# A change to a kernel

A Trainium2 kernel in raw Bass. Each change is traced through the code before it is run; then its result is given, and at the end why.

## The inputs

From the reference program:

~~~python
D_MODEL = 2048
BATCH = 1
SEQ = 512
DEPTH = 1
HEAD_DIM = 64
N_Q_HEADS = 16
N_KV_HEADS = 2
GROUP = N_Q_HEADS // N_KV_HEADS
WINDOW = 128
BLOCK = 128
ROT_DIM = HEAD_DIM // 4
ROPE_THETA = 500000.0
Q_W = N_Q_HEADS * HEAD_DIM
KV_W = N_KV_HEADS * HEAD_DIM
SSM_W = D_MODEL // 2
SSM_GC = 16
SSM_G = SSM_W // SSM_GC
SSM_P = 64
D_FF = 4 * D_MODEL
MIX_W = Q_W + SSM_W
IN_W = Q_W + 2 * KV_W + SSM_W + 2 * D_MODEL
EPS = 1e-6
kernel_name = "hybrid_swa_sink_s5_gated_block"
_drawn_inputs = setup_inputs
def setup_inputs(seed: int = 0) -> dict:
    key = jax.random.key(seed)
    ks = jax.random.split(key, 24)
    f32 = jnp.float32
    nrm = lambda k, shp, s: jax.random.normal(k, shp, f32) * s
    x = jax.random.normal(ks[0], (BATCH, SEQ, D_MODEL), f32)
    gain = lambda k: 1.0 + nrm(k, (DEPTH, D_MODEL), 0.02)
    n_idx = jnp.arange(SSM_P, dtype=f32)
    lam_re = -0.5 + nrm(ks[9], (DEPTH, SSM_G, SSM_P), 0.01)
    lam_im = jnp.pi * n_idx[None, None, :] + nrm(ks[10], (DEPTH, SSM_G, SSM_P), 0.01)
    log_dt = jax.random.uniform(ks[11], (DEPTH, SSM_G), f32, math.log(1e-3), math.log(1e-1))
    return {
        "x": x,
        "norm_mix_pre": gain(ks[1]),
        "norm_mix_post": gain(ks[2]),
        "norm_mlp_pre": gain(ks[3]),
        "norm_mlp_post": gain(ks[4]),
        "w_in": nrm(ks[5], (DEPTH, D_MODEL, IN_W), D_MODEL ** -0.5),
        "sinks": nrm(ks[6], (DEPTH, N_Q_HEADS), 0.5),
        "lam_re": lam_re,
        "lam_im": lam_im,
        "log_dt": log_dt,
        "b_re": nrm(ks[12], (DEPTH, SSM_G, SSM_P, SSM_GC), (2 * SSM_GC) ** -0.5),
        "b_im": nrm(ks[13], (DEPTH, SSM_G, SSM_P, SSM_GC), (2 * SSM_GC) ** -0.5),
        "c_re": nrm(ks[14], (DEPTH, SSM_G, SSM_GC, SSM_P), (2 * SSM_P) ** -0.5),
        "c_im": nrm(ks[15], (DEPTH, SSM_G, SSM_GC, SSM_P), (2 * SSM_P) ** -0.5),
        "d_skip": nrm(ks[16], (DEPTH, SSM_G, SSM_GC), 1.0),
        "w_glu": nrm(ks[17], (DEPTH, SSM_W, 2 * SSM_W), SSM_W ** -0.5),
        "w_branch": nrm(ks[18], (DEPTH, MIX_W, D_MODEL), (MIX_W // 2) ** -0.5),
        "w_out": nrm(ks[19], (DEPTH, D_MODEL, D_MODEL), D_MODEL ** -0.5),
        "w_up": nrm(ks[20], (DEPTH, D_MODEL, D_FF), D_MODEL ** -0.5),
        "w_down": nrm(ks[21], (DEPTH, D_FF, D_MODEL), D_FF ** -0.5),
    }
def setup_inputs(seed=0):
    import zlib
    import numpy as np
    out = dict(_drawn_inputs(seed))
    spreads = {}
    factors = {'norm_mix_pre': 2.876,
     'norm_mix_post': 3.72,
     'norm_mlp_pre': 14.307,
     'norm_mlp_post': 52.522,
     'sinks': 6.081,
     'lam_re': 200.0,
     'lam_im': 38.0,
     'log_dt': 39.944,
     'b_re': 52.896,
     'b_im': 52.96,
     'c_re': 52.76,
     'c_im': 53.168}
    for name, (base, spread) in spreads.items():
        noise = np.random.default_rng([zlib.crc32(name.encode()), seed]).standard_normal(out[name].shape)
        drawn = base * np.exp(spread * noise) if base else spread * noise
        out[name] = __import__('jax').numpy.asarray(drawn.astype(out[name].dtype))
    for name, factor in factors.items():
        out[name] = (out[name] * factor).astype(out[name].dtype)
    return out
~~~

## The kernel

This version passes the check below. Parts that the changes do not touch are left out, as marked.

~~~python
from contextlib import ExitStack
import numpy as np
import concourse.bass as bass
from concourse import mybir
F32 = mybir.dt.float32
F32R = mybir.dt.float32r
I32 = mybir.dt.int32
ALU = mybir.AluOpType
ACT = mybir.ActivationFunctionType
AX = mybir.AxisListType.X
P = 128
T = 512
D = 2048
FF = 4 * D
HEAD = 64
N_Q, N_KV = 16, 2
SSM_W, SSM_G, SSM_C, SSM_S = 1024, 64, 16, 64
ROT, THETA = 16, 500000.0
EPS = 1e-6
KT = D // P
CT = SSM_W // P
ST = SSM_G * SSM_S // P
NW = SSM_S * CT
RING = 4
EJ = 8
QC = T // 2
LC = QC // 2
N_SSM0, SSM_PER = 37, 7
NPOW = 9
TT_N = T // P
U_Q, U_U, U_GATE = 0, 20, 36
U_GLU, U_BR, U_OUT, U_UP = 100, 116, 148, 180
N_GROUP = FF // 512
N_UNIT = U_UP + 8 * N_GROUP
# ... lines 35 to 40 stand in the diff
WIN = 192
LOG2E = 1.4426950408889634
LN2_HI, LN2_LO = 0.693359375, -2.12194440e-4
MAGIC = 12582912.0
EXP_COEF = [1 / 5040., 1 / 720., 1 / 120., 1 / 24., 1 / 6., 0.5, 1.0]
TWO_PI = (6.28125, 0.00193500518798828125, 3.0199159819e-7)
PI_SAFE = 3.1415925
class Count:
    def __init__(self, sem):
        self.sem, self.n, self.turn, self.per = sem, 0, None, 0
    def value(self):
        return self.n if self.turn is None else self.turn * self.per + self.n
    def enter(self, turn, first, per):
        self.turn, self.per, self.at = turn, per, self.n
        self.n -= first * per
    def leave(self, first, end):
        done = self.n + first * self.per - self.at
        assert done == self.per, f"{self.sem}: {done} a turn, {self.per} given"
        self.n = self.at + (end - first) * self.per
        self.turn, self.per = None, 0
# ... lines 61 to 66 stand in the diff
    base = (nc.sbuf_base + 31) // 32 * 32
    def at(name, shape, kib, dt=F32):
        return nc.alloc_sbuf_tensor_at(name, [P] + shape, dt, offset=base + int(kib * 1024))
    RAW = at("w_raw", [RING, 4, 256], 0)
    WH = at("w_hi", [RING, 4, 256], 16, F32R)
    WL = at("w_lo", [RING, 4, 256], 32, F32R)
    HH = at("h_hi", [KT, T], 48, F32R)
    HL = at("h_lo", [KT, T], 80, F32R)
    YH = at("y_hi", [CT, T], 144, F32R)
    YL = at("y_lo", [CT, T], 160, F32R)
    OSH = at("o_ssm_hi", [CT, T], 80, F32R)
    OSL = at("o_ssm_lo", [CT, T], 96, F32R)
    ML = at("m_lo", [KT, T], 144, F32R)
    XT = at("x", [KT, T], 112)
    U = at("u", [CT, T], 112)
    Q = at("q", [8, T], 128)
    MH = at("m_hi", [KT, T], 112, F32R)
    NPB = 12
    PB = at("probs", [NPB, 2, 256], 144)
    PTB = at("probs_t", [2, 2, 4, P], 168)
    ROPE = at("rope", [2, T], 168)
    KV = at("kv_raw", [2, T], 172)
# ... lines 89 to 107 left out
    CST = [at(f"c_stage{k}", [2, 4, 2, 32], kib) for k, kib in enumerate((188.75, 202.5))]
    E = [at(f"rotation{k}", [4, 2, LC], kib) for k, kib in enumerate((191, 170.125))]
    PT = [at("rotation_tmp0", [2 * T // 2], 202.5), at("rotation_tmp1", [T], 164.125)]
    UHL = at("u_hi_lo", [2, T], 174.125, F32R)
    V = at("states", [2, 4, 2, QC + 2], 144)
    M0 = at("prod_cos", [2, QC], 160.125)
    M1 = at("prod_sin", [2, QC], 162.125)
    GS = at("gate_stage", [2, T], 178.125)
    BW = [at(f"b_weights{k}", [2, 2, 2, P], kib) for k, kib in enumerate((195, 166.125))]
    OAH = at("o_attn_hi", [CT, T], 48, F32R)
    OAL = at("o_attn_lo", [CT, T], 64, F32R)
    SG = at("glu_gate", [T], 176)
    OT = at("glu_out", [T], 178)
    GA = at("gate_attn", [2, T], 180)
    GB = at("gate_ssm", [2, T], 184)
    TA = at("branch_attn", [2, T], 188)
    TB = at("branch_sum", [2, T], 192)
    Z = at("mixed", [TT_N, D], 80)
    HL2 = at("h2_lo", [2, KT, 2 * P], 80, F32R)
    HH2 = at("h2_hi", [2, KT, 2 * P], 48, F32R)
    HH2F = at("x1_squares_unused", [D], 152)
    JUNK = at("squares_unused", [TT_N, T], 72)
# ... lines 130 to 135 stand in the diff
    WHD = [at(f"wd_hi{k}", [4, T], kib, F32R) for k, kib in enumerate((16, 24, 64))]
    WLD = [at(f"wd_lo{k}", [4, T], kib, F32R) for k, kib in enumerate((32, 40, 191))]
    ACC = at("mlp_acc", [2, 7, 2, T], 48)
    AF = [at(f"a_first_group{k}", [4, 2, 256], kib) for k, kib in enumerate((112, 120, 128, 136, 168, 104))]
    AS = [at(f"a_second_group{k}", [3, 2, 256], kib) for k, kib in enumerate((144, 150, 156, 162, 176, 182))]
    PLAIN = [at(f"wd_plain{k}", [4, T], kib) for k, kib in enumerate((128, 136, 168, 104))]
    X1F = [at(f"x1_back{t}", [D], kib) for t, kib in enumerate((144, 152, 160, 176))]
    G3 = at("gain_row_last", [D], 0)
    JUNK2 = at("final_squares_unused", [2, T], 8)
    DG = at("rstd_diagonal", [TT_N, P], 192)
    RSTD = at("rstd", [T], 199)
    IDENT = at("ident", [P], 201)
    ONES = at("ones", [P], 202)
    RSTD2 = at("rstd_mlp", [T], 202.5)
    G1C = at("gain_row", [T], 204.5)
    SSQ = at("row_square_sums", [TT_N, 4], 206.5)
    ROW = at("row_scalars", [8, TT_N], 206.5625)
    PW = at("powers", [NPOW, 2, ST], 204.5)
    MAG = at("decay_squared", [ST], 206.75)
    GAIN = at("gain", [4, KT], 206.875)
    COLS = at("cols", [32], 207.125)
    CY = at("carry", [6, 4], 207.25)
# ... lines 158 to 164 left out
    with ExitStack() as ctx:
        main = ctx.enter_context(nc.psum_tensor("main", [P, 4, T], F32))
        side = ctx.enter_context(nc.psum_tensor("side", [P, 4, T], F32))
        def sem(name):
            return ctx.enter_context(nc.semaphore(name))
        raw_landed = [sem(f"raw_landed{s}") for s in range(RING)]
        hi_ready, lo_ready, unit_done = sem("hi_ready"), sem("lo_ready"), sem("unit_done")
# ... lines 172 to 193 left out
            sem("bu_done"), sem("bu_read"), sem("state_ready"),
            sem("c_done"), sem("y_read"), sem("y_ready"))
        c_landed, bs_landed, gate_ready, gate_stored = (
            [sem("c_landed0"), sem("c_landed1")], sem("bs_landed"), sem("gate_ready"), sem("gate_stored"))
        rot_ready, pool_step, start_ready = sem("rot_ready"), sem("pool_step"), sem("start_ready")
        coef_ready, coef_turned, rows_ready, coef_stored, coef_landed = (
            sem("coef_ready"), sem("coef_turned"), sem("rows_ready"), sem("coef_stored"), sem("coef_landed"))
        ca_ready, bst_ready, cb_done, cbt_ready = (
            sem("ca_ready"), sem("bst_ready"), sem("cb_done"), sem("cbt_ready"))
        yh_ready, yl_ready, oah_ready, oal_ready = (
            sem("yh_ready"), sem("yl_ready"), sem("oah_ready"), sem("oal_ready"))
        sig_ready, osh_ready, osl_ready = sem("sig_ready"), sem("osh_ready"), sem("osl_ready")
        ga_landed, gb_landed, br_ready, mh_ready, ml_ready = (
            sem("ga_landed"), sem("gb_landed"), sem("br_ready"), sem("mh_ready"), sem("ml_ready"))
        sq_ready, row_done, row_std, x1_ready, x1_stored = (
            sem("sq_ready"), sem("row_done"), sem("row_std"), sem("x1_ready"), [sem(f"x1_stored{t}") for t in range(TT_N)])
        xr_landed, g1_landed, g3_landed = (
            [sem(f"xr_landed{t}") for t in range(TT_N)], sem("g1_landed"), sem("g3_landed"))
        turned, h2h_ready, h2l_ready, row_mixed = (
            sem("turned"), sem("h2h_ready"), sem("h2l_ready"), sem("row_mixed"))
        x1sq_ready, diag_ready, spread_done, rstd2_ready = (
            sem("x1sq_ready"), sem("diag_ready"), sem("spread_done"), sem("rstd2_ready"))
# ... lines 216 to 224 stand in the diff
        x1_back, out_ready, out_stored = sem("x1_back"), sem("out_ready"), sem("out_stored")
        dve_step = sem("dve_step")
        def x1_count(t, k):
            whole = t + 1 if t % 2 == 0 else t + k // 4 + 1
            return whole + 3 * (t // 2)
        def out_banks(i):
            return main if i % 2 else side
        S11, S12, S21, S22, S4, S5, S7 = range(7)
        FIRST = ((0, 3, S21), (1, 2, S5), (2, 1, S22), (3, 0, S12))
        SECOND = ((0, 2, S4), (1, 1, S7), (2, 0, S11))
        def is_first(s):
            return PASSES[s // PER][2]
        def column_of(s):
            return PASSES[s // PER][1]
        def pair_of(s):
            return PASSES[s // PER][0] * PER + s % PER
        def products_of(s):
            return FIRST if is_first(s) else SECOND
        def opens(s):
            p = s // PER
            return p == 0 or PASSES[p - 1][1:] != PASSES[p][1:]
        def closes(s):
            p = s // PER
            return s % PER == PER - 1 and (p + 1 == len(PASSES) or PASSES[p + 1][1:] != PASSES[p][1:])
        first_at, n_done, n_closed = [], [], 0
        for s in range(N_SET):
            first_at.append(n_closed)
            n_done.append(2 * sum(not closes(x) for x in range(s)))
            n_closed += len(products_of(s)) if closes(s) else 0
        N_PROD, N_DONE = n_closed, 2 * sum(not closes(x) for x in range(N_SET))
        def first_product(s):
            return first_at[s]
        def is_fresh(s):
            return PASSES.index(next(p for p in PASSES if p[1:] == PASSES[s // PER][1:])) in (s // PER, s // PER - 1) and s < 5 * PER
# ... lines 259 to 265 stand in the diff
        raw_sets = [s for s in range(N_SET) if is_first(s) or not is_early(s)]
        def third_of(s):
            return seconds.index(s)
        def raw_of(s):
            return raw_sets.index(s)
        def used(s, half):
            if s >= N_SET:
                return wd_done, N_DONE + 2 * (s - N_SET) + half + 1
            if closes(s):
                return prod_done, first_product(s) + (2 if half == 0 else len(products_of(s)))
            return wd_done, n_done[s] + half + 1
        def weights_of(s):
            return slice(0, 3) if is_first(s) else slice(1, 4)
        def set_buffer(s):
            return (s % 2, s % 2, s % 2, s % 2, 2, 0)[max(0, s - N_SET + 2)] if s >= N_SET else s % 2
        def pair_sums(s):
            raw = RAWD[raw_of(s) % 3]
            return TS[s % 2], raw, raw[:, slice(1, 3) if is_first(s) else slice(0, 2)]
        def set_part(s, half):
            if s >= N_SET:
                return PLAIN[s - N_SET][:, 2 * half:2 * half + 2]
            if half == (1 if is_first(s) else 0):
                return TS[s % 2][:]
            return RAWD[raw_of(s) % 3][:, 1:3] if is_first(s) else T3[third_of(s) % 2][:].unsqueeze(1)
        def part_ops(s, half):
            return slice(2 * half, 2 * half + (1 if half and s < N_SET and not is_first(s) else 2))
# ... lines 292 to 316 left out
        def _(sp):
            for h, landed in enumerate((first_raw, raw_landed[0])):
                sp.dma_start(RAW[:, 0, 2 * h:2 * h + 2],
                             wstream[0].rearrange("p (k m) -> p k m", k=4)[:, 2 * h:2 * h + 2]).then_inc(landed, 16)
            for k in (2, 3):
                sp.dma_start(XT[:, k], xT[k]).then_inc(x_first[k], 16)
            for n in range(1, RING):
                if n >= 2:
                    sp.wait_ge(*x_pair(n))
                sp.dma_start(RAW[:, n], wstream[n].rearrange("p (k m) -> p k m", k=4)).then_inc(raw_landed[n], 16)
            with sp.Fori(1, N_UNIT // RING) as i:
                for s in range(RING):
                    sp.wait_ge(lo_ready, (i - 1) * RING + s + 1)
                    sp.dma_start(RAW[:, s], wstream[i * RING + s].rearrange("p (k m) -> p k m", k=4)
                                 ).then_inc(raw_landed[s], 16)
            for n, s in enumerate(raw_sets):
                if n == 0:
                    sp.wait_ge(lo_ready, N_UNIT - 4)
                elif n < 3:
                    sp.wait_ge(lo_ready, N_UNIT - 3 + n)
                else:
                    x = raw_sets[n - 3]
                    if not is_early(x):
                        sp.wait_ge(wd_sum, summed.index(x) + 1)
                    if is_first(x):
                        sp.wait_ge(wd_lo, 2 * x + 1)
                    else:
                        sp.wait_ge(wd_third, thirds.index(x) + 1)
                if n == PER:
                    sp.wait_ge(a_stored, 16 * N_PAIR)
                    sp.wait_ge(unit_done, N_UNIT)
                    for kk in (4, 5):
                        sp.dma_start(AF[kk][:], a_dram[kk][:, 0:4]).then_inc(ax_landed[kk], 16)
                if n == PER + 3:
                    for kk in (4, 5):
                        sp.dma_start(AS[kk][:], a_dram[kk][:, 4:7]).then_inc(ay_landed[kk], 16)
                r, w = slice(1 if is_early(s) else 0, 3), weights_of(s)
                sp.dma_start(RAWD[n % 3][:, r], wdown[column_of(s), pair_of(s)][:, w.start + r.start:w.stop]
# ... lines 355 to 361 stand in the diff
                sp.dma_start(X1F[t][:], x1_dram[t]).then_inc(x1_back, 16)
            n = 0
            for t, parts in enumerate((1, 1, 1, 2)):
                for cb in range(2):
                    x = (first_rows, scaled_rows)[cb](t)
                    for c in range(parts):
                        n += 1
                        sp.wait_ge(out_ready, n)
                        r = slice(c * (2 // parts), (c + 1) * (2 // parts))
                        sp.dma_start(out[t][:, cb * 1024 + r.start * T:cb * 1024 + r.stop * T].rearrange("p (n c) -> p n c", c=T),
                                     x[:, r]).then_inc(out_stored, 16)
            sp.wait_ge(out_stored, 16 * n)
        @block.gpsimd
        def _(pool):
            nc.gpsimd.memset(ONES[:], 1.0).then_inc(ones_set, 1)
            for k in range(3):
                pool.dma_start(tmp[k][:], params[k]).then_inc(par_landed, 16)
            for r in range(2, KT // 2):
                if r < 5:
                    pool.wait_ge(x_first[r - 1], 16)
                else:
                    pool.wait_ge(*x_pair(r - 3))
# ... lines 384 to 396 left out
            for q in range(4):
                for g in range(2):
                    r = 32 * q + 16 * g
                    pool.dma_start(CW[r:r + 16].rearrange("p k (c s) -> p k c s", c=CT),
                                   coef_dram[:, :, q, g].unsqueeze(0).to_broadcast([16, 4, CT, SSM_S])
# ... lines 402 to 407 left out
            ptt = nc.gpsimd.tensor_tensor
            def rotation(c):
# ... lines 410 to 414 left out
                while n < LC:
                    k = n.bit_length()
                    pr, pi = (PW[:, k, x, tiles].unsqueeze(2).unsqueeze(3).to_broadcast([P, 4, 2, n]) for x in range(2))
                    by_sin = PT[min(c, 1)][:, 0:8 * n].rearrange("p (q r j) -> p q r j", q=4, r=2)
                    ptt(rot[:, :, :, n:2 * n], rot[:, :, :, 0:n], pr, ALU.mult)
                    plink(ptt(by_sin, rot[:, :, :, 0:n], pi, ALU.mult))
                    ptt(rot[:, :, 0, n:2 * n], rot[:, :, 0, n:2 * n], by_sin[:, :, 1], ALU.subtract)
                    ins = ptt(rot[:, :, 1, n:2 * n], rot[:, :, 1, n:2 * n], by_sin[:, :, 0], ALU.add)
# ... lines 423 to 437 left out
            def coef(k, c, width):
                x = AST[:, k, 4 * c:4 * c + 4]
                if width == 1:
                    return x.unsqueeze(2).to_broadcast([P, 4, 32])
                return x.unsqueeze(2).unsqueeze(3).to_broadcast([P, 4, 2, 32])
            def c_by_a(c):
# ... lines 444 to 446 left out
                ptt(ca, raw, coef(2, c, 2), ALU.mult)
                plink(ptt(t, raw, coef(3, c, 2), ALU.mult))
                ptt(ca[:, :, 0], ca[:, :, 0], t[:, :, 1], ALU.subtract)
                ptt(ca[:, :, 1], ca[:, :, 1], t[:, :, 0], ALU.add).then_inc(ca_ready, 1)
                pool.wait_ge(ca_ready, c + 1)
            def b_by_state(c):
# ... lines 453 to 456 left out
                ptt(BS[:, :, 0], BSR[:, :, 0], coef(0, c, 1), ALU.mult)
                ptt(BS[:, :, 1], BSR[:, :, 1], coef(4, c, 1), ALU.mult)
                plink(ptt(t, BSR[:], coef(1, c, 2), ALU.mult))
                ptt(BS[:, :, 0], BS[:, :, 0], t[:, :, 1], ALU.subtract)
                ptt(BS[:, :, 1], BS[:, :, 1], t[:, :, 0], ALU.subtract).then_inc(bst_ready, 1)
# ... lines 462 to 487 left out
            def load_gain(b):
                pool.dma_start(G1C[:], gain_rows[0:1, b * T:b * T + T].to_broadcast([P, T])).then_inc(g1_landed, 16)
            def load_x(t):
                pool.dma_start(XR[t][:], x_rows[t]).then_inc(xr_landed[t], 16)
            load_gain(0)
            for t in range(3):
                load_x(t)
            for b in range(1, 4):
                pool.wait_ge(bank_read, B_OUT + b)
                load_gain(b)
            pool.wait_ge(unit_done, U_OUT + 28)
            load_x(3)
            def block_sums(k):
                pool.wait_ge(a_ready, k + 1)
                ptt(OPS[:, 4:6], OPS[:, 1:3], OPS[:, 0:1].to_broadcast([P, 2, 256]), ALU.subtract)
                ptt(OPS[:, 6], OPS[:, 1], OPS[:, 3], ALU.subtract)
                ptt(OPS[:, 7:9], OPS[:, 0:3:2], OPS[:, 3:4].to_broadcast([P, 2, 256]), ALU.subtract).then_inc(sums_ready, 1)
            def store_blocks(k, n):
                pool.wait_ge(ops_lo, k + 1)
                pool.dma_start(a_dram[k][:, 0:n], STG[:, 0:n].bitcast(F32)).then_inc(a_stored, 16)
            def third_sum(s):
                n = third_of(s)
                raw = RAWD[raw_of(s) % 3]
                pool.wait_ge(wd_landed[raw_of(s) % 3], 16 * (raw_of(s) // 3 + 1))
# ... lines 512 to 517 stand in the diff
                x = ACC[:, 0, i]
# ... lines 519 to 529 stand in the diff
        @block.scalar
        def _(act):
            def hi(n, s, turns):
                act.wait_ge(raw_landed[s], turns * 16 + 16)
                if not isinstance(n, int) or n >= RING:
                    act.wait_ge(unit_done, n - (RING - 1))
                nc.scalar.activation(WH[:, s], RAW[:, s], ACT.Copy).then_inc(hi_ready, 1)
            def unit(n0, j, i=0, per=0):
                hi(i * per + (n0 + j), (n0 + j) % RING, i * (per // RING) + (n0 + j) // RING)
            act.dma_start(GAIN[:], gains.rearrange("p (a k) -> p a k", a=4)).then_inc(small_landed, 16)
            for k in range(2):
                act.dma_start(XT[:, k], xT[k]).then_inc(x_first[k], 16)
            def h_hi(ks):
                for k in ks:
                    if k < 4:
                        act.wait_ge(x_first[k], 16)
                    elif k % 2 == 0:
                        act.wait_ge(*x_pair(k // 2))
                    nc.scalar.activation(HH[:, k], XT[:, k], ACT.Copy, scale=GAIN[:, 0, k:k + 1]).then_inc(xh_ready, 1)
            def x_square(n):
                if n >= 2:
                    act.wait_ge(xsum_step, 1)
                nc.scalar.activation(SQX[:, n % 2], XT[:, 4 * n:4 * n + 4], ACT.Square).then_inc(xsq_ready, 1)
# ... lines 553 to 556 left out
            act.wait_ge(raw_landed[0], 16)
# ... lines 558 to 809 left out
            def plain_hi(k):
                act.wait_ge(a_ready, k + 1)
                if k >= 1:
                    act.wait_ge(a_stored, 16 * k)
                if k < N_PAIR - 2:
                    nc.scalar.activation(STG[:, 0:7:6, 0], OPS[:, 0:4:3], ACT.Copy).then_inc(ops_hi, 1)
                else:
                    nc.scalar.activation(STG[:, 0:4, 0], OPS[:, 0:4], ACT.Copy).then_inc(ops_hi, 1)
            def sums_hi(k):
                if k < N_PAIR - 2:
                    act.wait_ge(sums_ready, k + 1)
                    nc.scalar.activation(STG[:, 1:6, 0], OPS[:, 4:9], ACT.Copy).then_inc(ops_hi, 1)
            def load_first(k):
                act.wait_ge(a_stored, 16 * (k + 1))
                act.dma_start(AF[k % PER][:], a_dram[k][:, 0:4]).then_inc(ax_landed[k % PER], 16)
            def load_second(k):
                act.wait_ge(a_stored, 16 * (k + 1))
                act.dma_start(AS[k % PER][:], a_dram[k][:, 4:7]).then_inc(ay_landed[k % PER], 16)
            plain_hi(0)
            for h in range(1, N_GROUP):
                for j in range(8):
                    unit(U_UP + 8 * h, j)
                    if h == 1 and j == 0:
                        sums_hi(0)
                    if j in (1, 5):
# ... lines 835 to 841 stand in the diff
                if s < 2:
                    act.wait_ge(unit_done, N_UNIT - 3 + 2 * s + half)
                elif s == N_SET + 2:
                    act.wait_ge(block_ready, 8)
                elif s == N_SET + 3:
                    act.wait_ge(*used(N_SET, half))
# ... lines 848 to 858 stand in the diff
            down_hi(0, 0)
            down_hi(0, 1)
            down_hi(1, 0)
            down_hi(1, 1)
            plain_hi(N_PAIR - 1)
            def first_copy(s, j):
                k = first_product(s) + j
                act.wait_ge(prod_done, k + 1)
                nc.scalar.activation(ACC[:, column_of(s), products_of(s)[j][2]], prod_banks(k), ACT.Copy
                                     ).then_inc(prod_read, 1)
            for s in range(N_SET + 2):
                n = len(products_of(s)) if s < N_SET and closes(s) and is_fresh(s) else 0
                for half, js in enumerate((range(0, min(2, n)), range(2, n))):
                    for j in js:
                        first_copy(s, j)
                    down_hi(s + 2, half)
                if s < N_SET and s // (2 * PER) % 2 == 1:
                    k = (s // (4 * PER) + 1) * PER + s % PER
                    if is_first(s) and k < N_PAIR:
                        load_first(k)
                    elif not is_first(s) and k < N_PAIR - 2:
                        load_second(k)
# ... lines 881 to 907 left out
        def _(v):
# ... lines 909 to 917 left out
            def lo(n, s):
                v.wait_ge(hi_ready, n + 1)
                tt(WL[:, s], RAW[:, s], WH[:, s].bitcast(F32), ALU.subtract).then_inc(lo_ready, 1)
            def unit(n0, j, i=0, per=0):
                lo(i * per + (n0 + j), (n0 + j) % RING)
            def pair(b):
                return main[:, 2 * (b % 2):2 * (b % 2) + 2]
            def both(ap):
                return ap.unsqueeze(1).to_broadcast([P, 2, T])
            def h_lo(ks):
                for k in ks:
                    v.wait_ge(xh_ready, k + 1)
                    stt(out=HL[:, k], in0=XT[:, k], scalar=GAIN[:, 0, k:k + 1],
                        in1=HH[:, k].bitcast(F32), op0=ALU.mult, op1=ALU.subtract).then_inc(xl_ready, 1)
# ... lines 932 to 983 left out
            def coefficients_end():
# ... lines 985 to 990 left out
                link(tt(A[10], A[10], A[9], ALU.subtract))
# ... lines 992 to 999 left out
            def b_bar():
# ... lines 1001 to 1008 left out
                link(tt(br, br, t1, ALU.subtract))
                link(tt(bi, bi, cr, ALU.mult))
                link_to(tt(bi, bi, t2, ALU.add), bb_ready, 1)
            def b_even():
# ... lines 1013 to 1020 left out
                tt(er, er, t1, ALU.subtract)
                link_to(tt(ei, ei, t2, ALU.add), b1_ready, 1)
            def powers(part):
                t1, t2 = A[8], A[9]
                for k in range(1, 5) if part == 1 else range(5, NPOW):
# ... lines 1026 to 1028 left out
                    tt(PW[:, k, 0], t1, t2, ALU.subtract)
                    link(stt(out=PW[:, k, 1], in0=c_, scalar=2.0, in1=s_, op0=ALU.mult, op1=ALU.mult))
            def rotation_start(part):
# ... lines 1032 to 1034 left out
                for k in (0, 1) if part == 0 else range(2, EJ.bit_length() - 1):
# ... lines 1036 to 1039 left out
                    pr = PW[:, k + 1, 0].unsqueeze(2).to_broadcast([P, ST, n])
                    pi = PW[:, k + 1, 1].unsqueeze(2).to_broadcast([P, ST, n])
                    tt(t1, er, pr, ALU.mult)
                    link(tt(t2, ei, pi, ALU.mult))
                    link(tt(E0[:, :, 0, n:2 * n], t1, t2, ALU.subtract))
# ... lines 1045 to 1077 left out
            def mask_scores(a):
# ... lines 1079 to 1083 left out
                mask = mask.unsqueeze(1).to_broadcast([P, 2, r.stop - r.start])
                return stt(out=probs(a % NPB, a // 4), in0=side[:, 0:2, r],
                           scalar=HEAD ** -0.5, in1=mask, op0=ALU.mult, op1=ALU.min).then_inc(scores_read, 1)
            def maxima(g, half):
                v.wait_ge(scores_read, 4 * g + 2 * half + 2)
                a = (4 * g + 2 * half) % NPB
                mx = MX[:, g % 2, 4 * half:4 * half + 4].rearrange("p (a h) -> p a h", a=2)
# ... lines 1091 to 1095 left out
            def maxima_done(g):
# ... lines 1097 to 1099 left out
                tt(SMK[:, g % 2], sinks, mx, ALU.subtract)
# ... lines 1101 to 1114 left out
            def b_lo(k):
                v.wait_ge(bh_ready, k + 1)
                x, e = ((BB, 1), (BE, 0))[k]
                link_to(tt(BC[:, :, 1, e], x[:], BC[:, :, 0, e].bitcast(F32), ALU.subtract), bl_ready, k + 1)
# ... lines 1119 to 1122 left out
            tt(WL[:, 0, 0:2], RAW[:, 0, 0:2], WH[:, 0, 0:2].bitcast(F32), ALU.subtract).then_inc(first_lo, 1)
# ... lines 1124 to 1126 left out
            tt(WL[:, 0, 2:4], RAW[:, 0, 2:4], WH[:, 0, 2:4].bitcast(F32), ALU.subtract).then_inc(lo_ready, 1)
# ... lines 1128 to 1180 left out
            def rotate_in(c, q):
                s = c * 4 + q
                e, x = E[c % 2], V[:, c % 2, q]
                cos_, nsin = (e[:, q, r].unsqueeze(1).to_broadcast([P, 4, LC]) for r in range(2))
# ... lines 1185 to 1197 left out
                tt(x[:, 0, 1:1 + QC], M0[:, 0], M1[:, 1], ALU.subtract)
                mark(tt(x[:, 1, 1:1 + QC], M0[:, 1], M1[:, 0], ALU.add))
            def scans(c):
                x = V[:, c % 2]
                def scan(q, r, k, first):
                    a = x[:, q, r, 1 + k * LC:1 + (k + 1) * LC]
                    m = MAG[:, 4 * c + q:4 * c + q + 1].to_broadcast([P, LC])
# ... lines 1205 to 1217 left out
                link(tt(CY[:, 5], CY[:, 2], CY[:, 3], ALU.subtract))
# ... lines 1219 to 1222 left out
            def rotate_back(c, q):
                s = c * 4 + q
                e, x = E[c % 2], V[:, c % 2, q]
                cos_, nsin = (e[:, q, r].unsqueeze(1).unsqueeze(1).to_broadcast([P, 2, 2, LC]) for r in range(2))
# ... lines 1227 to 1234 left out
                tt(x[:, 1, 1:1 + QC], M1[:, 0], M0[:, 1], ALU.subtract).then_inc(state_ready, 1)
# ... lines 1236 to 1248 left out
            def u_lo(c):
                v.wait_ge(uh_ready, c + 1)
                tt(UHL[:, 1].rearrange("p (two j) -> p two j", two=2), U[:, c].rearrange("p (j two) -> p two j", two=2),
                   UHL[:, 0].bitcast(F32).rearrange("p (two j) -> p two j", two=2), ALU.subtract).then_inc(ul_ready, 1)
            def y_lo(c):
                v.wait_ge(yh_ready, c + 1)
                tt(YL[:, c], U[:, c], YH[:, c].bitcast(F32), ALU.subtract).then_inc(yl_ready, 1)
# ... lines 1256 to 1294 left out
            def glu_lo(b):
                v.wait_ge(osh_ready, b + 1)
                link_to(tt(OSL[:, b], OT[:], OSH[:, b].bitcast(F32), ALU.subtract), osl_ready, b + 1)
            for j in range(2, 16):
# ... lines 1299 to 1305 left out
                if j in (4, 6):
                    for k in range(2 * j - 8, 2 * j - 4):
                        v.wait_ge(oah_ready, k + 1)
                        tt(OAL[:, k], Q[:, k], OAH[:, k].bitcast(F32), ALU.subtract).then_inc(oal_ready, 1)
# ... lines 1310 to 1318 left out
            def branch_lo(p):
                v.wait_ge(mh_ready, p + 1)
                t = bass.ds(p * 2, 2)
                link_to(tt(ML[:, t], TB[:], MH[:, t].bitcast(F32), ALU.subtract), ml_ready, p + 1)
# ... lines 1323 to 1374 left out
            def h2_lo(p, c):
# ... lines 1376 to 1378 left out
                for i in range(2):
                    k = 2 * c + i
                    ins = stt(out=HL2[:, p, k], in0=side[:, c % 4, 2 * i * P:2 * i * P + 2 * P],
                              scalar=GAIN[:, 2, k:k + 1], in1=HH2[:, p, k].bitcast(F32),
                              op0=ALU.mult, op1=ALU.subtract)
# ... lines 1384 to 1418 left out
            def plain_lo(k):
                if k < N_PAIR - 2:
                    v.wait_ge(ops_hi, 2 * k + 1)
                    tt(STG[:, 0:7:6, 1], OPS[:, 0:4:3], STG[:, 0:7:6, 0].bitcast(F32), ALU.subtract)
                else:
                    v.wait_ge(ops_hi, N_PAIR - 1 + k)
                    link_to(tt(STG[:, 0:4, 1], OPS[:, 0:4], STG[:, 0:4, 0].bitcast(F32), ALU.subtract), ops_lo, k + 1)
            def sums_lo(k):
                if k < N_PAIR - 2:
                    v.wait_ge(ops_hi, 2 * k + 2)
                    link_to(tt(STG[:, 1:6, 1], OPS[:, 4:9], STG[:, 1:6, 0].bitcast(F32), ALU.subtract), ops_lo, k + 1)
# ... lines 1430 to 1453 left out
            def two_sums(s):
                o, raw, pair_ = pair_sums(s)
                one = raw[:, 0:1] if is_first(s) else raw[:, 2:3]
                v.wait_ge(wd_landed[raw_of(s) % 3], 16 * (raw_of(s) // 3 + 1))
                if s >= 2:
                    v.wait_ge(wd_lo, 2 * s - 2)
                elif s == 1:
                    v.wait_ge(lo_ready, N_UNIT)
                tt(o[:], one.to_broadcast([P, 2, T]), pair_, ALU.add).then_inc(wd_sum, 1)
            def down_lo(s, half):
                v.wait_ge(wd_hi, 2 * s + half + 1)
                r, b = part_ops(s, half), set_buffer(s)
                tt(WLD[b][:, r], set_part(s, half), WHD[b][:, r].bitcast(F32), ALU.subtract).then_inc(wd_lo, 1)
            def gather(s, j):
                k, slot = first_product(s) + j, products_of(s)[j][2]
                o = ACC[:, column_of(s), slot]
# ... lines 1470 to 1472 left out
            COMBINE = ((S22, S12, ALU.add), (S22, S21, ALU.subtract), (S12, S5, ALU.add), (S22, S11, ALU.add),
                       (S21, S4, ALU.add), (S11, S4, ALU.add), (S11, S7, ALU.add), (S11, S5, ALU.subtract))
            def combine(cb, i):
                o, y, op = COMBINE[i]
                x = ACC[:, cb]
                v.wait_ge(prod_read, N_PROD - (7 if cb == 0 else 0) - (3 if i < 3 else 0))
                if i:
                    v.wait_ge(block_ready, 8 * cb + i)
                tt(x[:, o], x[:, o], x[:, y], op).then_inc(block_ready, 1)
            if not is_early(0):
                two_sums(0)
            down_lo(0, 0)
            if not is_early(1):
# ... lines 1486 to 1488 left out
            if not is_early(2):
                two_sums(2)
            up(N_PAIR - 1)
            down_lo(1, 1)
            plain_lo(N_PAIR - 1)
            for s in range(N_SET):
                if s + 3 < N_SET and not is_early(s + 3):
                    two_sums(s + 3)
                n = len(products_of(s)) if closes(s) and not is_fresh(s) else 0
                for half, js in enumerate((range(0, min(n, 2)), range(2, n))):
                    for j in js:
                        gather(s, j)
                    down_lo(s + 2, half)
                p, kk = s // PER - (len(PASSES) - 4), s % PER
                if p in (1, 3) and kk < 3:
                    combine(p // 2, kk)
                if p == 2 and kk < 5:
                    combine(0, 3 + kk)
            for half in range(2):
                down_lo(N_SET + 2, half)
            for i in range(3, 8):
                combine(1, i)
            for half in range(2):
                down_lo(N_SET + 3, half)
# ... lines 1513 to 1524 left out
            def rows_out(t, cb, r=slice(0, 2)):
                x = (first_rows, scaled_rows)[cb](t)[:, r]
                y = X1F[t][:, cb * 1024 + r.start * T:cb * 1024 + r.stop * T].rearrange("p (n c) -> p n c", c=T)
# ... lines 1528 to 1556 left out
            for cb in range(2):
                for c in range(2):
                    rows_out(t, cb, slice(c, c + 1))
        @block.tensor
        def _(pe):
            mm = nc.tensor.matmul
            def product(n, s, banks, m0, xh, xl, k0, first, last, between=None, ready=None, halves=False):
                if halves:
                    pe.wait_ge(first_lo, 1)
                else:
                    pe.wait_ge(lo_ready, n + 1)
                for k in range(4):
                    if halves and k == 2:
                        pe.wait_ge(lo_ready, n + 1)
# ... lines 1571 to 1606 left out
            def attention(slot, k):
                for g in group_of(slot, N_SLOT0 + 3) if k == 0 else ():
# ... lines 1609 to 1616 left out
                    else:
                        for h in range(2):
# ... lines 1619 to 1623 left out
                            for b, d in enumerate(heads):
                                mm(outs[b], wide[b][:, d], PTB[:, b, 0, :, q], start=True, stop=False)
                            for b, d in enumerate(heads):
# ... lines 1627 to 1676 left out
            def bu(c):
# ... lines 1678 to 1689 left out
                for r in range(2):
                    for e in range(2):
                        for k, (wp, up_) in enumerate(((0, 0), (1, 0), (0, 1))):
# ... lines 1693 to 1697 left out
            def cb(c):
# ... lines 1699 to 1724 left out
            for n in range(U_GATE, U_GLU):
# ... lines 1726 to 1731 left out
                for c in ssm_at(n, 4):
                    cb(c)
# ... lines 1734 to 1757 left out
            def product_rows(n, s, banks, xh, xl, k0, first, last):
                pe.wait_ge(lo_ready, n + 1)
# ... lines 1760 to 1798 left out
            for t in range(TT_N):
                for j in range(4):
                    if t == 0:
                        pe.wait_ge(lo_ready, n0 + j + 1)
# ... lines 1803 to 1807 left out
                    elif j == 3:
# ... lines 1809 to 1812 left out
            def half_product(p, j):
                pe.wait_ge(lo_ready, U_UP + j + 1)
# ... lines 1815 to 1835 left out
            for h in range(N_GROUP):
                for j in range(4 if h == 0 else 0, 8):
                    if h == 0 and j == 4:
                        pe.wait_ge(bank_read, B_UP)
                    elif j % 4 == 0:
# ... lines 1841 to 1851 left out
            def down_product(s, j, o):
                kk = s % PER
                op, a, _ = products_of(s)[j]
                x = (AF if is_first(s) else AS)[kk].bitcast(F32R)
                for q in range(2):
                    ins = down_mm(o[:, q], x, a, slice(q * P, q * P + P), WHD[s % 2][:, op], WLD[s % 2][:, op],
                                  kk == 0 and opens(s), closes(s))
                return ins
            for s in range(N_SET):
                n = len(products_of(s))
                for j in range(n):
                    k = first_product(s) + j
                    if j in (0, 2):
                        pe.wait_ge(wd_lo, 2 * s + j // 2 + 1)
                    if j == 0 and s // PER % 4 < 2:
                        pe.wait_ge((ax_landed if is_first(s) else ay_landed)[s % PER], 16 * (s // (4 * PER) + 1))
                    if s % PER == 0 and opens(s) and k >= 4:
                        pe.wait_ge(prod_read, k - 3)
                    elif s % PER == 0 and opens(s) and k >= 2:
# ... lines 1871 to 1874 left out
                    elif j in (1, n - 1):
# ... lines 1876 to 1881 left out
            s = N_SET
            pe.wait_ge(ax_landed[0], 16 * (N_ROUND + 1))
            for kh in range(2):
                pe.wait_ge(wd_lo, 2 * s + kh + 1)
# ... lines 1886 to 1892 left out
            pe.wait_ge(wd_lo, 2 * s + 4)
# ... lines 1894 to 1898 left out
            pe.wait_ge(wd_lo, 2 * s + 8)
            for t in range(TT_N):
                for n in range(2):
                    if n == 0:
                        pe.wait_ge(prod_read, N_PROD + t + 1)
                    for kk in range(2):
                        for kh in range(2):
                            ins = plain(s + 2 + kk, kh, 2 * (t // 2) + n, t % 2, plain_banks(t)[:, n],
                                        kk + kh == 0, kk + kh == 2)
# ... lines 1908 to 1921 left out
def stream(w_in, w_glu, w_branch, w_out, w_up):
# ... lines 1923 to 1938 left out
    assert len(g) == N_UNIT
    return np.stack(g)
def down_sets(w):
    t = w.reshape(N_PAIR, 2, P, 2, 2, T)
# ... lines 1943 to 1946 left out
def shape_constants():
    half = ROT // 2
    inv = np.float32(THETA) ** (-np.arange(half, dtype=np.float32) * np.float32(2.0) / np.float32(ROT))
    ang = np.arange(T, dtype=np.float32)[None, :] * inv[:, None].astype(np.float32)
    cos, sin = np.ones((P, T), np.float32), np.zeros((P, T), np.float32)
    for h in (0, HEAD):
        for d in range(half):
            for e in (d, d + half):
# ... lines 1955 to 1966 left out
def padded_c(re, im):
    out = np.zeros((CT, 2, SSM_S, 4, 2, 2, SSM_C), np.float32)
    for r, c in enumerate((re, im)):
# ... lines 1970 to 1973 left out
def b_by_states(re, im):
    out = np.zeros((CT, 2, SSM_S, 4, 2, 2, SSM_C), np.float32)
    for r, b in enumerate((re, im)):
# ... lines 1977 to 1980 left out
def kernel(**inputs):
# ... lines 1982 to 1990 left out
    arrays = {
        "wstream": stream(one["w_in"], one["w_glu"], one["w_branch"], one["w_out"], one["w_up"]),
        "wdown": down_sets(one["w_down"]),
# ... lines 1994 to 2008 left out
    args = [nc.dram_tensor(k, v.shape, mybir.dt.from_np(v.dtype), kind="ExternalInput").ap()
            for k, v in arrays.items()]
    out = nc.dram_tensor("out_t", (TT_N, P, D), F32, kind="ExternalOutput").ap()
# ... lines 2012 to 2014 left out
~~~

## The check

Each version is built for the chip and then run in the instruction-level simulator with its race detector on. The run must end, and the outputs must be finite and agree with the reference within bounds. A version can fail by a data race, a semaphore race, a deadlock, NaN or inf, wrong values, a read of memory that it has not written, or a refusal by the build. The simulator fills memory that was never written with NaN and refuses most reads of bytes that still belong to an earlier tile.

## Change 1, to the kernel above

~~~diff
--- before.py
+++ after.py
@@ -35,6 +35,8 @@
 N_PAIR = FF // 256
 N_ROUND, PER, N_SET = 5, 6, 120
 PASSES = [(r,) + p for r in range(N_ROUND) for p in ((0, True), (0, False), (1, True), (1, False))[::-1 if r % 2 else 1]]
+EARLY = [(0, 0, k) for k in range(3)] + [(r, cb, 3) for r in range(4) for cb in range(2) if r + cb]
+EARLY += [(1, 0, 0), (2, 0, 0)] + [(4, cb, k) for cb in range(2) for k in range(PER)]
 B_GATE, B_GLU, B_BR, B_OUT, B_UP = 9, 25, 33, 49, 53
 B_END = B_UP + N_PAIR
 N_SLOT0 = 24
@@ -61,6 +63,7 @@
 def build(nc, wstream, wdown, xT, x_rows, gains, gain_rows, params, b_rows, b_state, c_pad, consts, cols, out):
     gate_dram = nc.dram_tensor("gate_scratch", [16, P, 2 * T], F32, kind="Internal").ap()
     a_dram = nc.dram_tensor("a_scratch", [N_PAIR, P, 7, 2, 256], F32, kind="Internal").ap()
+    sums_dram = nc.dram_tensor("weight_sums", [len(EARLY), P, 5, T], F32, kind="Internal").ap()
     x1_dram = nc.dram_tensor("x1_scratch", [TT_N, P, D], F32, kind="Internal").ap()
     b_dram = nc.dram_tensor("b_scratch", [P, CT, 2, 2, 2, SSM_S], F32, kind="Internal").ap()
     coef_dram = nc.dram_tensor("coef_scratch", [4, CT, 4, 2, SSM_S], F32, kind="Internal").ap()
@@ -130,6 +133,8 @@
     XR = [at(f"x_rows{t}", [D], kib) for t, kib in enumerate((176, 184, 192, 112))]
     OPS = at("a_blocks", [9, 256], 168)
     STG = at("a_blocks_hi_lo", [7, 2, 256], 177, F32R)
+    SRAW = [at(f"early_raw{k}", [4, T], kib) for k, kib in enumerate((112, 120))]
+    SSUM = [at(f"early_sums{k}", [5, T], kib) for k, kib in enumerate((128, 138))]
     RAWD = [at(f"wd_raw{k}", [3, T], kib) for k, kib in enumerate((191, 0, 6))]
     TS = [at(f"wd_sums{k}", [2, T], kib) for k, kib in enumerate((197, 12))]
     T3 = [at(f"wd_third{k}", [T], kib) for k, kib in enumerate((204.5, 188))]
@@ -216,9 +221,12 @@
         a_ready, sums_ready, ops_hi, ops_lo, a_stored = (
             sem("a_ready"), sem("sums_ready"), sem("ops_hi"), sem("ops_lo"), sem("a_stored"))
         ax_landed, ay_landed = [sem(f"ax_landed{k}") for k in range(PER)], [sem(f"ay_landed{k}") for k in range(PER)]
-        wd_landed, plain_landed = [sem(f"wd_landed{k}") for k in range(3)], [sem(f"plain_landed{k}") for k in range(4)]
+        wd_landed = [sem(f"wd_landed{k}") for k in range(3)]
         wd_sum, wd_third, wd_hi, wd_lo, wd_done = (
             sem("wd_sum"), sem("wd_third"), sem("wd_hi"), sem("wd_lo"), sem("wd_done"))
+        early_landed, early_stored = (
+            [sem("early_landed0"), sem("early_landed1")], [sem("early_stored0"), sem("early_stored1")])
+        early_ready = sem("early_ready")
         prod_done, prod_read, block_ready = sem("prod_done"), sem("prod_read"), sem("block_ready")
         tail_done, row_sum, fsq_ready, scaled, fb_ready, fstd_ready = (
             sem("tail_done"), sem("row_sum"), sem("fsq_ready"), sem("scaled"), sem("fb_ready"), sem("fstd_ready"))
@@ -259,7 +267,7 @@
         def prod_banks(k):
             return (side if k % 4 < 2 else main)[:, 2 * (k % 2):2 * (k % 2) + 2]
         def is_early(s):
-            return False
+            return (PASSES[s // PER][0], column_of(s), s % PER) in EARLY
         seconds = [s for s in range(N_SET) if not is_first(s)]
         summed = [s for s in range(N_SET) if not is_early(s)]
         thirds = [s for s in seconds if not is_early(s)]
@@ -355,7 +363,7 @@
                              ).then_inc(wd_landed[n % 3], 16)
             sp.wait_ge(prod_done, N_PROD - 3)
             for s in range(4):
-                sp.dma_start(PLAIN[s][:], wdown[s // 2, N_PAIR - 2 + s % 2]).then_inc(plain_landed[s], 16)
+                sp.dma_start(PLAIN[s][:], wdown[s // 2, N_PAIR - 2 + s % 2]).then_inc(raw_landed[s], 16)
             sp.wait_ge(prod_done, N_PROD)
             sp.dma_start(G3[:], gain_rows[1:2].to_broadcast([P, D])).then_inc(g3_landed, 16)
             for t in range(TT_N):
@@ -512,6 +520,35 @@
                 if n >= 2:
                     pool.wait_ge(wd_lo, 2 * seconds[n - 2] + 2)
                 ptt(T3[n % 2][:], raw[:, 0], raw[:, 1], ALU.subtract).then_inc(wd_third, 1)
+            def load_sums(s):
+                u = EARLY.index((PASSES[s // PER][0], column_of(s), s % PER))
+                if s == 1:
+                    pool.wait_ge(lo_ready, N_UNIT)
+                elif s >= 2:
+                    pool.wait_ge(wd_lo, 2 * s - 2)
+                pool.dma_start(TS[s % 2][:], sums_dram[u][:, 0:2] if is_first(s) else sums_dram[u][:, 2:4]
+                               ).then_inc(early_landed[s % 2], 16)
+                if not is_first(s):
+                    n = third_of(s)
+                    if n >= 2:
+                        pool.wait_ge(wd_lo, 2 * seconds[n - 2] + 2)
+                    pool.dma_start(T3[n % 2][:], sums_dram[u][:, 4]).then_inc(early_stored[n % 2], 16)
+            def early_load(n):
+                r, cb, kk = EARLY[n]
+                if n >= 2:
+                    pool.wait_ge(early_ready, n - 1)
+                pool.dma_start(SRAW[n % 2][:], wdown[cb, r * PER + kk]).then_inc(early_landed[n % 2], 16)
+            def early_sums(n):
+                b12, b11, b21, o = SRAW[n % 2][:, 0:1], SRAW[n % 2][:, 1:3], SRAW[n % 2][:, 3:4], SSUM[n % 2]
+                pool.wait_ge(early_landed[n % 2], 16 * (n // 2 + 1))
+                if n >= 2:
+                    pool.wait_ge(early_stored[n % 2], 16 * (n // 2))
+                ptt(o[:, 0:2], b12.to_broadcast([P, 2, T]), b11, ALU.add)
+                ptt(o[:, 2:4], b21.to_broadcast([P, 2, T]), b11, ALU.add)
+                ptt(o[:, 4], SRAW[n % 2][:, 1], SRAW[n % 2][:, 2], ALU.subtract).then_inc(early_ready, 1)
+            def early_store(n):
+                pool.wait_ge(early_ready, n + 1)
+                pool.dma_start(sums_dram[n], SSUM[n % 2][:]).then_inc(early_stored[n % 2], 16)
             def by_gain(i):
                 pool.wait_ge(fsq_ready, 2 * i + 2)
                 pool.wait_ge(g3_landed, 16)
@@ -519,11 +556,23 @@
                 ptt(x, x, G3[:, i % 2 * T:i % 2 * T + T].unsqueeze(1).to_broadcast([P, 2, T]), ALU.mult).then_inc(scaled, 1)
             for k in range(N_PAIR - 2):
                 block_sums(k)
+                if k == 0:
+                    early_load(0)
+                    early_load(1)
+                if 1 <= k <= len(EARLY):
+                    early_sums(k - 1)
+                    early_store(k - 1)
+                    if k + 1 < len(EARLY):
+                        early_load(k + 1)
                 store_blocks(k, 7)
             for k in range(N_PAIR - 2, N_PAIR):
                 store_blocks(k, 4)
+            for b in range(2):
+                pool.wait_ge(early_stored[b], 16 * ((len(EARLY) + 1 - b) // 2))
             for s in range(N_SET):
-                if not is_first(s):
+                if is_early(s):
+                    load_sums(s)
+                elif not is_first(s):
                     third_sum(s)
             for i in range(4):
                 by_gain(i)
@@ -835,7 +884,10 @@
                         plain_hi(2 * h - 1 + j // 4)
                     if j in (2, 6):
                         sums_hi(2 * h - 1 + j // 4)
-                    if h == 4 and j >= 4:
+                    if h == 14 and j == 4:
+                        for b in range(2):
+                            act.wait_ge(early_stored[b], 16 * ((len(EARLY) + 1 - b) // 2))
+                    if h == 14 and j >= 4:
                         load_first(j - 4)
                         load_second(j - 4)
             def down_hi(s, half):
@@ -848,11 +900,16 @@
                 else:
                     act.wait_ge(*used(s - 2, half))
                 if s >= N_SET:
-                    act.wait_ge(plain_landed[s - N_SET], 16)
+                    act.wait_ge(raw_landed[s - N_SET], 16 * (N_UNIT // RING + 1))
+                elif half == (1 if is_first(s) else 0) and is_early(s):
+                    act.wait_ge(early_landed[s % 2], 16 * len(EARLY) // 2 + 16 * sum(is_early(x) for x in range(s % 2, s + 1, 2)))
                 elif half == (1 if is_first(s) else 0):
                     act.wait_ge(wd_sum, summed.index(s) + 1)
                 elif half == 0:
                     act.wait_ge(wd_landed[raw_of(s) % 3], 16 * (raw_of(s) // 3 + 1))
+                elif is_early(s):
+                    n = third_of(s)
+                    act.wait_ge(early_stored[n % 2], 16 * len(EARLY) // 2 + 16 * sum(is_early(seconds[x]) for x in range(n % 2, n + 1, 2)))
                 else:
                     act.wait_ge(wd_third, thirds.index(s) + 1)
                 nc.scalar.activation(WHD[set_buffer(s)][:, part_ops(s, half)], set_part(s, half), ACT.Copy).then_inc(wd_hi, 1)
~~~

### Trace

1. Hunks in order.
- EARLY: a list of (round, column block, pair index), 3 + 7 + 2 + 12 = 24 entries.
- `sums_dram`: DRAM scratch [24, 128, 5, 512].
- SRAW at 112 and 120 KiB (8 KiB each); SSUM at 128 and 138 KiB (10 KiB each).
- Semaphores: `plain_landed` goes; `early_landed`, `early_stored` (two each) and `early_ready` arrive.
- `is_early` now depends on EARLY.
- PLAIN loads on SP increment `raw_landed[s]`.
- Pool gains `load_sums`, `early_load`, `early_sums`, `early_store`, calls to them in the pair loop, a wait on `early_stored`, and an early branch in the set loop.
- Act: `load_first`/`load_second` for 0..3 move from h == 4 to h == 14 behind an `early_stored` wait; `down_hi` gains early waits and the renamed plain wait.

2. Names and counts. PLAIN: N_UNIT = 180 + 8*16 = 308, so each slot takes 308/4 = 77 loads. Slot 0's first half goes to `first_raw` and its second half to `raw_landed[0]`, so every slot stands at 16*77 after the stream. PLAIN adds one, and `down_hi` waits for 16*(77+1) = 1248. The count agrees. No reference to `plain_landed` remains in the printed lines.

3. Pool's early pipeline. At k = 0 it issues `early_load(0)` and `early_load(1)`. At k = 1, `early_sums(0)` waits `early_landed[0]` >= 16, then `early_store(0)` waits `early_ready` >= 1, then `early_load(2)` waits `early_ready` >= 1 before overwriting SRAW[0]. At a middle trip, k = 13, `early_sums(12)` waits `early_landed[0]` >= 112 and `early_stored[0]` >= 96, which means stores 0, 2, ..., 10 have landed, so SSUM[0] is free. Last, k = 24: `early_sums(23)` waits `early_landed[1]` >= 192. Each semaphore has one DMA in flight, so the Trainium skill's DMA page warning about two DMAs sharing a semaphore does not bite. The three `ptt` calls read only DMA-landed SRAW and write disjoint SSUM parts. They are SBUF operands of elementwise ops, legal for this engine. The single increment sits on the third op. The GPSIMD page says each core serves its own 16 partitions of every instruction, and an instruction completes when all eight are done; a core's third share follows its first two. That much holds.

4. Does the new staging collide with AF/AS? AF[0..3] cover 112 to 144 KiB and AS[0] covers 144 to 150, overlapping SSUM[1] at 138 to 148. Act's h == 14, j == 4 wait is 16*((24+1-b)//2) = 192 for both b, so all 24 stores have landed before `load_first(0)`. Act has by then issued `sums_hi(27)`, and Pool needs only pair 24 to finish the stores, so this wait is reachable. XR[3], at 112 to 120 KiB, is the previous tenant of SRAW[0]. Its last accesses, including any x1 store, lie in left-out lines, so its release cannot be judged here; `early_load(0)` follows `a_ready` >= 1.

5. RAWD and the raw list. SP loads rows `r = slice(1, 3)` for an early first set, and `set_part` reads `[:, 1:3]` of it for half 0. Row 0 is read only by `two_sums`, which is skipped for early sets. Early second sets leave `raw_sets`, and their parts come from TS and T3, so `raw_of` is not asked for them. SP's reuse wait for early x keeps `wd_lo` >= 2x+1, which covers half 0, the only reader. `seconds`, `thirds` and `summed` keep the indices consistent.

6. `load_sums` reuse. TS[s % 2] is overwritten after `wd_lo` >= 2s-2, meaning both halves of set s-2 are subtracted. The act threshold for s = 0 is 16*24//2 + 16*1 = 192 + 16 = 208 on `early_landed[0]`: twelve SRAW loads plus the load for set 0. The arithmetic is right. The remaining question is when that thirteenth increment can be issued.

7. Which sets are early at the start? PASSES[0] = (0, 0, True), so s = 0, 1, 2 have triples (0,0,0), (0,0,1), (0,0,2), all in EARLY. So the DVE does not call `two_sums(0)`, and set 0's sums come only from Pool's `load_sums(0)`.

8. Pool's order at the end of the pair loop:
`for k in range(N_PAIR - 2, N_PAIR): store_blocks(k, 4)`, then the `early_stored` waits, then `for s in range(N_SET): if is_early(s): load_sums(s)`.
`store_blocks(31, 4)` begins with `pool.wait_ge(ops_lo, k + 1)`, here 32. So `load_sums(0)` is issued only once `ops_lo` reaches 32.

9. Who brings `ops_lo` to 32? Each pair k < 30 gives one increment in `sums_lo(k)`, and pairs 30 and 31 give one each in `plain_lo`. So 32 needs `plain_lo(31)`. That first waits `v.wait_ge(ops_hi, N_PAIR - 1 + k)` = 62. Pairs 0..29 give two `ops_hi` increments each (60), `plain_hi(30)` gives the 61st (issued at h == 15, j == 5: 2*15-1+1 = 30), and the 62nd comes from `plain_hi(31)`.

10. Where does act issue `plain_hi(31)`? The printed order is `down_hi(0, 0)`, `down_hi(0, 1)`, `down_hi(1, 0)`, `down_hi(1, 1)`, `plain_hi(N_PAIR - 1)`. `down_hi(0, 0)` waits on unit_done and `wd_landed`, which SP supplies. `down_hi(0, 1)`: set 0 is a first set, half 1 matches, and `is_early(0)` is true, so the wait is `early_landed[0]` >= 208.

11. The cycle closes. Act stands at `early_landed[0]` >= 208, needing Pool's `load_sums(0)`. Pool stands at `store_blocks(31)`, needing `ops_lo` 32. DVE's `plain_lo(31)` needs `ops_hi` 62, which act issues after `down_hi(0, 1)`. DVE even sits earlier, at `down_lo(0, 1)` or soon after, because it also needs `wd_hi` from the same act instruction, and `down_lo(1, 1)` stands before `plain_lo(31)` in its order.

12. Can another issuer satisfy the 208? `early_landed[0]` is incremented only in `early_load` (twelve even n, 192) and `load_sums`. Its total stays 192 until Pool passes the block stores. In the earlier form `wd_sum` from the DVE's own `two_sums(0)` met this wait, with no path through Pool; `third_sum` started with second sets, which do not come before s = 6. Nothing printed breaks the circle.

13. Other places, briefly. The T3 wait counts 192 plus 16 for each early second set of the same parity in `seconds`, up to and including this one, which match the `early_stored` increments. Set 0's TS[0] at 197 to 201 KiB is never reached.

14. Weighing. The cycle act -> Pool -> DVE -> act follows from wait values and program order, so it holds on every schedule. The unseen release of XR[3] before `early_load(0)` is only a possible race. The forecast is that the run stops in the down-projection's start, with act waiting for `early_landed[0]`.

Verdict before the run: it deadlocks (chance of passing: 3 in 100).

### Result

The version deadlocked.

~~~text
DeadlockException: Deadlock detected!
simulate(): machine quiescent with 10 timeline(s) still parked — deadlock:
  Core 0: DVE waits for ACT, ACT waits for PL, PL waits for DVE.
  The program has branches, so an instruction said to be still to come may never run.
  Core 0: DVE is stuck at I-6922 (TensorTensor, kernel.py:1523): wd_hi (Sem234) is 1 and must be >= 2. ACT I-3387 (Activation, kernel.py:915) would add 1, but ACT is stuck at it; 246 more instructions would add to it.
  Core 0: ACT is stuck at I-3387 (Activation, kernel.py:915): early_landed0 (Sem237) is 192 and must be >= 208. PL I-1403 (DMACopy, kernel.py:529) would add 16, but comes 2 instructions after I-1400, where PL is stuck; 19 more instructions would add to it.
  Core 0: PL is stuck at I-1400 (DMACopy, kernel.py:515): ops_lo (Sem215) is 31 and must be >= 32. DVE I-6933 (TensorTensor, kernel.py:1482) would add 1, but comes 6 instructions after I-6922, where DVE is stuck.
  Core 0: SP is stuck at I-259 (DMACopy, kernel.py:362): wd_lo (Sem235) is 1 and must be >= 3. DVE I-6922 (TensorTensor, kernel.py:1523) would add 1, but DVE is stuck at it; 246 more instructions would add to it.
  Core 0: PE is stuck at I-16254 (EventSemaph
~~~

## Trying a fix

Step 11 found the cycle: ACT holds at `early_landed0` 192 of 208, PL at `ops_lo` 31 of 32, DVE at `wd_hi` 1 of 2. Sets 0 and 1 both precede `plain_hi(31)`, so Pool must issue both loads between `store_blocks(30, 4)` and `store_blocks(31, 4)`.

~~~diff
--- before.py
+++ after.py
@@ -566,9 +566,11 @@
                         early_load(k + 1)
                 store_blocks(k, 7)
-            for k in range(N_PAIR - 2, N_PAIR):
-                store_blocks(k, 4)
+            store_blocks(N_PAIR - 2, 4)
             for b in range(2):
                 pool.wait_ge(early_stored[b], 16 * ((len(EARLY) + 1 - b) // 2))
-            for s in range(N_SET):
+            for s in range(2):
+                load_sums(s)
+            store_blocks(N_PAIR - 1, 4)
+            for s in range(2, N_SET):
                 if is_early(s):
                     load_sums(s)
~~~

`load_sums(0)` now needs only `ops_lo` 31, and `load_sums(1)` also `lo_ready` 308; neither depends on `plain_hi(31)`. Set 2 is wanted only after it. Load counts stay the same, and later loads follow `wd_lo` of the set two before. The new risk is an earlier write of `TS[0]` at 197 KiB over `XR[2]`, whose release is likely covered through the DVE's earlier work. Sets from 6 on run for the first time. Chance of passing: 85 in 100.

The patched version passed the check.

The run confirms that the cycle is gone; the patched version was not run on a chip. The patch cures the fault and keeps every early sum. Three wordings are too strong. "`load_sums(0)` now needs only `ops_lo` 31": it also stands behind Pool's two `early_stored` waits for 192, which Pool's own 24 early stores meet. "Pool must issue both loads between" the stores: to avoid this cycle they have only to precede `store_blocks(31, 4)`, unless ACT's and the DVE's orders change. "Sets from 6 on run for the first time": so do sets 1 to 5. The release of `XR[2]` stays a guess at left-out lines.

## Why change 1 failed

The deciding rule, from the code, is that each engine's program order puts the needed increment behind its own wait. Before the change `wd_sum` met ACT's wait, fed by the DVE's own `two_sums(0)`, with no path through Pool. The waits are real semaphore waits, so by the code a chip would hang too (not run).

The trace in hindsight. The forecast was right. Steps 8 to 11 decided it, and they hold. The message also bears out step 11 on the DVE, which stopped before `plain_lo(31)`. Step 4's doubt about the release of `XR[3]` before `early_load(0)` rested on left-out lines. The first run got past those loads and reported no race, and the patched version keeps the same `early_load` code and passed, so the checker has no objection there.

To carry over. When a producer's work moves to another engine's queue, list what that queue waits on before the new increment, and follow each of those waits back to see whether it needs the engine that will wait for that increment.
